# A change to a kernel

A Trainium2 kernel in Tile. Each change is traced through the code before it is run; then its result is given, and at the end why.

## The inputs

From the reference program:

~~~python
D_MODEL = 1024
BATCH = 1
SEQ = 256
DEPTH = 1
N_META = 16
BLOCK = 128
D_FF = 2816
EPS = 1e-6
NEG_INF = -1e30
MLA_HEADS = 8
MLA_Q_RANK = 256
MLA_KV_RANK = 128
MLA_NOPE_DIM = 64
MLA_ROPE_DIM = 32
MLA_QK_DIM = MLA_NOPE_DIM + MLA_ROPE_DIM
MLA_V_DIM = 64
ROPE_THETA = 10000.0
FOX_HEADS = 8
FOX_HEAD_DIM = 64
D_MIX = MLA_HEADS * MLA_V_DIM + FOX_HEADS * FOX_HEAD_DIM
IN_SPLITS = (MLA_Q_RANK, MLA_KV_RANK, MLA_ROPE_DIM, 3 * FOX_HEADS * FOX_HEAD_DIM, FOX_HEADS)
D_IN = sum(IN_SPLITS)
HG_HEADS = 8
HG_DK = 128
HG_DV = D_MODEL // HG_HEADS
HG_KW = HG_HEADS * HG_DK
HG_VW = HG_HEADS * HG_DV
HG_CHUNK = 32
CONV_WIDTH = D_MODEL
CONV_K = 31
IN_SIZES = (HG_KW, HG_KW, HG_VW, HG_VW, CONV_WIDTH, CONV_WIDTH, D_MODEL, D_MODEL)
IN_SPLITS_2 = tuple(int(s) for s in np.cumsum(IN_SIZES)[:-1])
N_IN = sum(IN_SIZES)
PEER_HEADS = 8
PEER_NKEYS = 128
PEER_EXPERTS = PEER_NKEYS * PEER_NKEYS
PEER_DQ = 256
PEER_TOPK = 16
PEER_BLOCK = 128
_drawn_inputs = setup_inputs
def setup_inputs(seed=0):
    out = dict(first_inputs(seed))
    for name, value in second_inputs(seed + 1).items():
        if name != "x":
            out[name + "_2"] = value
    return out
def setup_inputs(seed=0):
    import zlib
    import numpy as np
    out = dict(_drawn_inputs(seed))
    spreads = {}
    factors = {'g_ffn1': 5.328,
     'g_mix': 5.182,
     'g_cq': 8.0,
     'g_ckv': 8.0,
     'g_q_mla': 8.0,
     'g_k_mla': 8.0,
     'g_q_fox': 8.0,
     'g_k_fox': 8.0,
     'g_ffn2': 6.301,
     'ada_b_2': 3.912,
     'norm1_g_2': 8.0,
     'hg_norm_g_2': 45.881,
     'conv_b_2': 64.0,
     'conv_ln_g_2': 64.0,
     'conv_ln_b_2': 64.0,
     'norm2_g_2': 59.456,
     'final_g_2': 7.932}
    for name, (base, spread) in spreads.items():
        noise = np.random.default_rng([zlib.crc32(name.encode()), seed]).standard_normal(out[name].shape)
        drawn = base * np.exp(spread * noise) if base else spread * noise
        out[name] = jnp.asarray(drawn.astype(out[name].dtype))
    for name, factor in factors.items():
        out[name] = (out[name] * factor).astype(out[name].dtype)
    return out
~~~

## The kernel

This version passes the check below. Parts that the changes do not touch are left out, as marked.

~~~python
import math
from contextlib import ExitStack, contextmanager
import numpy as np
import concourse.bass as bass
import concourse.tile as tile
from concourse import mybir
from concourse._compat import with_exitstack
F32 = mybir.dt.float32
F32R = mybir.dt.float32r
BF16 = mybir.dt.bfloat16
U32 = mybir.dt.uint32
AF = mybir.ActivationFunctionType
ALU = mybir.AluOpType
AX = mybir.AxisListType
PSUM = bass.MemoryType.PSUM
EPS = 1e-6
NEG = -1e30
NM = 16
S = 256
T1 = NM + S
KC = 8
NF = 22
NH = 8
KEYS = 128
TOPK = 16
POOL_TAPS = 5
COLS = [
    ("g_ffn1", 8), ("g_mix", 8), ("g_ffn2", 8), ("norm1_g", 8), ("norm2_g", 8), ("hg_g", 8),
    ("conv_b", 8), ("ln_g", 8), ("ln_b", 8), ("final_g", 8), ("lb0", 8), ("lb1", 8), ("c", 8),
    ("ada_b", 48), ("g_cq", 2), ("g_ckv", 1), ("gq", 1), ("gk", 1), ("gks", 1), ("gqf", 1), ("gkf", 1),
    ("b_f", 1), ("conv_w", 248),
]
COL = {}
_o = 0
for _n, _w in COLS:
    COL[_n] = (_o, _w)
    _o += _w
NCOL = _o
@with_exitstack
def two_blocks(ctx: ExitStack, tc: tile.TileContext, A, out):
    nc = tc.nc
    act, vec, pool, pe = nc.scalar, nc.vector, nc.gpsimd, nc.tensor
    const = ctx.enter_context(tc.tile_pool(name="const", bufs=1))
    cols = const.tile([128, NCOL], F32, name="cols")
    nc.sync.dma_start(out=cols, in_=A["cols"])
    ident = const.tile([128, 128], F32, name="ident")
    ones = const.tile([128, 128], F32, name="ones")
    vec.memset(ones, 1.0)
    eps = const.tile([128, 1], F32, name="eps")
    vec.memset(eps, EPS)
    def col(name, k=0, p0=0, p1=128):
        o = COL[name][0] + k
        return cols[p0:p1, o:o + 1]
    xp = ctx.enter_context(tc.tile_pool(name="x", bufs=1))
    dram = ctx.enter_context(tc.tile_pool(name="hd", bufs=1, space=bass.MemoryType.DRAM))
    hs = ExitStack()
    hp = hs.enter_context(tc.tile_pool(name="h", bufs=1, side="right"))
    stages = ExitStack()
    sm = hs.enter_context(tc.tile_pool(name="sm", bufs=2, side="right"))
    wp = ctx.enter_context(tc.tile_pool(name="w", bufs=3))
    wx = stages.enter_context(tc.tile_pool(name="wx", bufs=1))
    streamed = [0]
    banks = []
    @contextmanager
    def psum(**tags):
        with tc.tile_pool(name="ps", bufs=1, space=PSUM) as p:
            banks.append((p, tags))
            yield
            banks.pop()
    def bank(name):
        p, tags = banks[-1]
        t = p.tile([128, 512], F32, name=name, tag=name, bufs=tags[name])
        return t
    def weights(ap, n=1024, e=None, parts=1, four=True):
        p = wx if four and streamed[0] % 4 == 3 else wp
        streamed[0] += 1
        raw = p.tile([128, 1024], F32, name="wraw")
        hi = p.tile([128, 1024], F32R, name="whi")
        lo = p.tile([128, 1024], F32R, name="wlo")
        for i in range(parts):
            c = slice(i * n // parts, (i + 1) * n // parts)
            nc.sync.dma_start(out=raw[:, c], in_=ap[:, c])
            act.copy(hi[:, c], raw[:, c])
            (e or vec).tensor_sub(lo[:, c], raw[:, c], hi[:, c])
        return hi, lo
    def mm3(o, wh, wl, xh, xl, first, last):
        pe.matmul(o, lhsT=wh, rhs=xh, start=first, stop=False)
        pe.matmul(o, lhsT=wh, rhs=xl, start=False, stop=False)
        pe.matmul(o, lhsT=wl, rhs=xh, start=False, stop=last)
    def project(o, w, xs, n=KC, t0=0, t1=None):
        hi, lo = w
        for k in range(n):
            c = slice(k * 128, (k + 1) * 128)
            xh, xl = xs[k]
            mm3(o, hi[:, c], lo[:, c], xh[:, t0:t1], xl[:, t0:t1], k == 0, k == n - 1)
    def rstd_of(o, ssum, n):
        act.activation(o, ssum, AF.Sqrt, bias=eps[:o.shape[0]], scale=1.0 / n)
        vec.reciprocal(o, o)
    def rstd_full(p, acc, n, T, name, b="sum"):
        s = bank(b)
        tc.keep_in_program_order(pe.matmul(s[:, :T], lhsT=ones, rhs=acc, start=True, stop=True))
        r = p.tile([128, T], F32, name=name, bufs=1)
        rstd_of(r, s[:, :T], n)
        return r
    def sum_squares(p, xs, T, e=None):
        e = e or pool
        acc = p.tile([128, T], F32, name="ss_acc", bufs=1)
        for k, x in enumerate(xs):
            sq = acc if k == 0 else p.tile([128, T], F32, name="ss_sq", bufs=2)
            if e is pool:
                pool.tensor_mul(sq, x, x)
            else:
                act.activation(sq, x, AF.Square)
            if k:
                e.tensor_add(acc, acc, sq)
        return acc
    def split_scaled(p, xs, gains, T, nm="x"):
        res = []
        for k, x in enumerate(xs):
            hi = p.tile([128, T1], F32R, name=f"{nm}h{k}", bufs=1)
            lo = p.tile([128, T1], F32R, name=f"{nm}l{k}", bufs=1)
            act.activation(hi[:, :T], x, AF.Copy, scale=gains[k])
            vec.scalar_tensor_tensor(lo[:, :T], x, gains[k], hi[:, :T], op0=ALU.mult, op1=ALU.subtract)
            res.append((hi, lo))
        return res
    def split(p, x, T, nm, bufs=1):
        hi = p.tile([x.shape[0], T], F32R, name=nm + "h", bufs=bufs)
        lo = p.tile([x.shape[0], T], F32R, name=nm + "l", bufs=bufs)
        act.copy(hi, x)
        vec.tensor_sub(lo, x, hi)
        return hi, lo
    rows = hp.tile([8, 12, 128], F32R, name="rows")
    first = weights(A["w1_gu"][0], parts=2)
    h = []
    for k in range(KC):
        t = hp.tile([128, T1], F32, name=f"h{k}")
        nc.sync.dma_start(out=t, in_=A["x"][k])
        h.append(t)
    nc.sync.dma_start(out=ident, in_=A["ident"])
    def ffn(xs, T, gname, wgu, wd, g0, g1, wg=None):
        with tc.tile_pool(name="ffn", bufs=2) as p, psum(mm=6, sum=1, ada=1):
# ... lines 142 to 146 left out
            def gate_up(f):
                res = []
                for e2 in range(2):
                    w = wg if wg and 2 * f + e2 == 0 else weights(wgu[2 * f + e2])
                    o = bank("mm")
                    project(o[:, :T], w, x3, t1=T)
                    res.append(o)
                return res
            ahead = [gate_up(0), gate_up(1)]
            r = rstd_full(sm, ss, 1024, T, "rstd")
            if wg:
                raw = p.tile([8, 12, 128], F32, name="raw", bufs=1)
                nc.sync.dma_start(out=raw, in_=A["rows"])
                pool.tensor_copy(rows, raw)
            for f in range(NF):
                pg, pu = ahead.pop(0)
                g = p.tile([128, T], F32, name="g")
                vec.tensor_mul(g, pg[:, :T], r)
                act.activation(g, g, AF.Silu)
                if f + 2 < NF:
                    ahead.append(gate_up(f + 2))
                u = p.tile([128, T], F32, name="u")
                vec.tensor_mul(u, pu[:, :T], r)
                vec.tensor_mul(u, u, g)
                a3.append(split(p, u, T, f"a{f}"))
                if f % 7 < rate:
                    next(side)
            tc.keep_in_program_order(act.activation(dry, eps, AF.Sqrt))
            for d in range(KC):
                for _ in range(2):
                    next(side, None)
                o = bank("mm")
                for n, (c0, nk) in enumerate(((0, 8), (8, 8), (16, 6))):
                    hi, lo = weights(wd[d, :, c0 * 128:(c0 + nk) * 128], nk * 128)
# ... lines 181 to 185 left out
    def mixer():
        es = ExitStack()
        p = es.enter_context(tc.tile_pool(name="mix", bufs=1))
        pw = es.enter_context(tc.tile_pool(name="mixw", bufs=2))
        es.enter_context(psum(mm=2, sum=1, sc=2, pt=1, pm=1, po=1))
        rope = p.tile([128, 2, T1], F32, name="rope")
        nc.sync.dma_start(out=rope, in_=A["rope"])
        masks = p.tile([128, 128 + NM + T1], F32, name="masks")
        nc.sync.dma_start(out=masks, in_=A["masks"])
        sel = p.tile([128, 12, 8], F32, name="sel")
        nc.sync.dma_start(out=sel, in_=A["sel"])
        es.enter_context(tc.manual_schedule(engines={mybir.EngineType.PE}))
        x3 = split_scaled(xp, h, [col("g_mix", k) for k in range(KC)], T1)
        ss = sum_squares(sm, h, T1)
        def win(i, t0, n, b="mm", ks=range(KC), o=None, w=None):
            o = o or bank(b)
            hi, lo = w or weights(A["w_in"][i], e=vec if i < 4 else pool)
            for k in ks:
                c = slice(k * 128, (k + 1) * 128)
                mm3(o[:, :n], hi[:, c], lo[:, c], x3[k][0][:, t0:t0 + n], x3[k][1][:, t0:t0 + n], k == 0, k == KC - 1)
            return o
        def by_token(src, name):
            o = bank("sum")
            for i in range(2):
                pe.transpose(o[:, 8 * i:8 * i + 8], src[:, i * 128:(i + 1) * 128], ident[:8, :8])
            t = p.tile([128, 2, 8], F32, name=name)
            vec.tensor_copy(t, o[:, :16].rearrange("p (a b) -> p a b", a=2))
            return t
        def head_rstd(o, n, T, name):
            q = p.tile([8, T1], F32, name=name)
            rstd_of(q[:, :T], o[:8, :T], n)
            return q[:, :T]
        eps2 = p.tile([128, 1], F32, name="eps2")
        vec.memset(eps2, EPS * EPS)
        guard = p.tile([128, 8], F32, name="guard")
# ... lines 221 to 224 left out
        rx = r[:, NM:]
        cqo.append(win(1, NM, S))
        ckvo = win(2, 0, T1, "sc")
        misc = win(3, 0, T1, "sc")
        for c in range(2):
            t = p.tile([128, S], F32, name=f"cq{c}")
            vec.tensor_mul(t, cqo[c][:, :S], rx)
            cq.append(t)
            hi, lo = (p.tile([128, S], F32R, name=f"cq{c}{n}") for n in "hl")
            act.activation(hi, t, AF.Copy, scale=col("g_cq", c))
            vec.scalar_tensor_tensor(lo, t, col("g_cq", c), hi, op0=ALU.mult, op1=ALU.subtract)
            cq3.append((hi, lo))
        ckv = p.tile([128, T1], F32, name="ckv")
        vec.tensor_mul(ckv, ckvo[:, :T1], r)
        sq_cq = sum_squares(pw, cq, S, vec)
        sq_ckv = pw.tile([128, T1], F32, name="ksq", bufs=3)
        act.activation(sq_ckv, ckv, AF.Square)
        kpe = p.tile([128, T1], F32, name="kpe")
        vec.tensor_mul(kpe[64:96], misc[64:96, :T1], r[64:96])
        kps = p.tile([128, T1], F32, name="kps")
        vec.tensor_mul(kps[64:96], misc[32:64, :T1], r[32:64])
        fl = p.tile([8, T1], F32, name="fl")
        vec.tensor_mul(fl, misc[0:8, :T1], r[0:8])
        FK, FQ, FV = [], [], [p.tile([128, 512], F32, name=f"FV{i}") for i in range(3)]
        fsq = {}
        def fox(dst, i, t0, T, nm):
            c = len(dst)
            o = bank("mm")
            w = weights(A["w_in"][i], e=pool)
            win(i, t0, T, ks=range(4), o=o, w=w)
            yield
            win(i, t0, T, ks=range(4, 8), o=o, w=w)
            dst.append(p.tile([128, T], F32, name=f"{nm}{c}"))
            vec.tensor_mul(dst[c], o[:, :T], r[:, t0:])
            t = p.tile([128, T1], F32, name=f"sq{c}")
            act.activation(t[:, :T], dst[c], AF.Square)
            fsq[nm, c] = t
            yield
        def foxes():
            for c in range(4):
                yield from fox(FK, 4 + c, 0, T1, "fk")
            for c in range(4):
                yield from fox(FQ, 8 + c, NM, S, "fq")
        parts = foxes()
        def step(n):
            for _ in range(n):
                next(parts)
        def sum_fox(nm, T):
            o = bank("sum")
            for c in range(4):
                pe.matmul(o[:8, :T], lhsT=sel[:, 8 + c], rhs=fsq[nm, c][:, :T], start=c == 0, stop=c == 3)
            return o
        step(1)
        rk_ = rstd_full(pw, sq_ckv, 128, T1, "rstd_ckv", "po")
        vec.scalar_tensor_tensor(ckv, ckv, col("g_ckv"), rk_, op0=ALU.mult, op1=ALU.mult)
        ckh, ckl = split(p, ckv, T1, "ckv")
        rot = p.tile([128, T1], F32, name="rot")
        vec.scalar_tensor_tensor(rot[64:96], kpe[64:96], col("gk", 0, 64, 96), rope[64:96, 0], op0=ALU.mult, op1=ALU.mult)
        vec.scalar_tensor_tensor(kps[64:96], kps[64:96], col("gks", 0, 64, 96), rope[64:96, 1], op0=ALU.mult, op1=ALU.mult)
        vec.tensor_add(rot[64:96], rot[64:96], kps[64:96])
        kpq = p.tile([128, T1], F32, name="kpq")
        pool.memset(kpq, 0.0)
        pool.tensor_mul(kpq[64:96], kpe[64:96], kpe[64:96])
        step(4)
        K = [p.tile([96, T1], F32, name=f"K{q}") for q in range(NH)]
        wkv = weights(A["w_ukv"], e=pool)
        ksq = []
        for c in range(4):
            o = bank("mm" if c % 2 else "sc")
            cs = slice(c * 128, (c + 1) * 128)
            mm3(o[:, :T1], wkv[0][:, cs], wkv[1][:, cs], ckh, ckl, True, True)
            t = pw.tile([128, T1], F32, name="ksq", bufs=3)
            act.activation(t, o[:, :T1], AF.Square)
            ksq.append(t)
            act.activation(K[2 * c][0:64], o[0:64, :T1], AF.Copy, scale=col("gk", 0, 0, 64))
            vec.tensor_scalar(K[2 * c + 1][0:64], o[64:128, :T1], col("gk", 0, 0, 64), None, op0=ALU.mult)
            if c == 1:
                ksum = bank("pt")
                pe.matmul(ksum[:8, :T1], lhsT=ones[:, :8], rhs=kpq, start=True, stop=False)
            if c == 2:
                for n in range(2):
                    pe.matmul(ksum[:8, :T1], lhsT=sel[:, 8 + n], rhs=ksq[n], start=False, stop=False)
        V = []
        for i, t0 in enumerate((NM, NM + 128, 0)):
            o = bank("mm" if i == 1 else "sc")
            mm3(o, ckh[:, t0:t0 + 128], ckl[:, t0:t0 + 128], wkv[0][:, 512:], wkv[1][:, 512:], True, True)
            t = p.tile([128, 512], F32, name=f"V{i}")
            if i < 2:
                act.copy(t, o)
            else:
                pool.memset(t, 0.0)
                act.copy(t[:NM], o[:NM])
            V.append(t)
        for n in range(2, 4):
            pe.matmul(ksum[:8, :T1], lhsT=sel[:, 8 + n], rhs=ksq[n], start=False, stop=n == 3)
        rk = split(p, head_rstd(ksum, 96, T1, "rk"), T1, "rk")
        step(3)
        vec.tensor_scalar(fl, fl, col("b_f", 0, 0, 8), None, op0=ALU.add)
        e = p.tile([8, T1], F32, name="fe")
        tc.keep_in_program_order(act.activation(e, fl, AF.Abs))
        act.activation(e, e, AF.Exp, scale=-1.0)
        act.activation(e, e, AF.Ln, bias=1.0)
        tc.keep_in_program_order(act.activation(dry, eps, AF.Sqrt))
        cum = [p.tile([8, S + T1], F32, name=f"cum{i}") for i in range(2)]
        for t in cum:
            pool.memset(t[:, :S], 0.0)
        vec.scalar_tensor_tensor(cum[0][:, S:], fl, 0.0, e, op0=ALU.min, op1=ALU.subtract)
        def run_sum():
            s = 1
            while s < T1:
                tc.keep_in_program_order(pool.tensor_add(cum[1][:, S:], cum[0][:, S:], cum[0][:, S - s:S - s + T1]))
                cum.reverse()
                s *= 2
                yield
        summing = run_sum()
        def add_more(n):
            for _ in range(n):
                next(summing, None)
        gg = p.tile([128, 1], F32, name="gg")
        vec.tensor_mul(gg, col("gqf"), col("gkf"))
        def scale_key(q):
            o = bank("pt" if q % 2 else "po")
            for n in range(2):
                pe.matmul(o[0:96, :T1], lhsT=rows[:, q, 0:96], rhs=rk[n], start=n == 0, stop=n == 1)
            vec.tensor_mul(K[q][0:64], K[q][0:64], o[0:64, :T1])
            vec.tensor_mul(K[q][64:96], rot[64:96], o[64:96, :T1])
        def scale_fox(c):
            o = bank("sum")
            for n in range(2):
                pe.matmul(o[:, :T1], lhsT=rows[:, 8 + c], rhs=rfk[n], start=n == 0, stop=n == 1)
            vec.scalar_tensor_tensor(FK[c], FK[c], gg, o[:, :T1], op0=ALU.mult, op1=ALU.mult)
        Q = []
        qsqs = []
        qsum = bank("pm")
        pe.matmul(qsum[:8, :S], lhsT=guard[:, :8], rhs=sq_cq, start=True, stop=False)
        def sum_q(q0, q1):
            for q in range(q0, q1):
                pe.matmul(qsum[:8, :S], lhsT=sel[0:96, q], rhs=qsqs[q], start=False, stop=q == NH - 1)
        for g in range(2):
            wh, wl = weights(A["w_uq"][g], e=pool)
            for q4 in range(4):
                q = 4 * g + q4
                o = bank("sc")
                for c in range(2):
                    cs = slice((q4 * 2 + c) * 128, (q4 * 2 + c + 1) * 128)
                    mm3(o[:, :S], wh[:, cs], wl[:, cs], cq3[c][0], cq3[c][1], c == 0, c == 1)
                t = pw.tile([96, S], F32, name="qsq", bufs=4)
                act.activation(t, o[0:96, :S], AF.Square)
                qsqs.append(t)
                qt = p.tile([96, S], F32, name=f"Q{q}")
                vec.scalar_tensor_tensor(qt, o[0:96, :S], col("gq", 0, 0, 96), rope[0:96, 0, NM:], op0=ALU.mult, op1=ALU.mult)
                t = pw.tile([96, S], F32, name="qsw")
                vec.scalar_tensor_tensor(t[64:96], o[96:128, :S], col("gq", 0, 96, 128), rope[96:128, 1, NM:], op0=ALU.mult, op1=ALU.mult)
                pool.tensor_add(qt[64:96], qt[64:96], t[64:96])
                Q.append(qt)
                if q == 1:
                    rfk = split(p, head_rstd(sum_fox("fk", T1), 64, T1, "rfk"), T1, "rfk")
# ... lines 382 to 392 left out
        PM = [p.tile([128, S], F32, name=f"PM{i}") for i in range(2)]
# ... lines 394 to 397 left out
        def decay(q):
# ... lines 399 to 401 left out
            add = pw.tile([128, n0 + T1], F32, name="decay", bufs=4)
# ... lines 403 to 410 left out
        def attend(n, qT, kT, rr, forget=False):
            q = n % 8
            add = decays.pop(q) if forget else masks
            sc = bank("sc")
            for i, c0, w in blocks:
                pe.matmul(sc[:, c0:c0 + w], lhsT=qT[:, i * 128:(i + 1) * 128], rhs=kT[:, :w], start=True, stop=True)
            P = pw.tile([128, n0 + T1], F32, name="P", bufs=4)
            mn = pw.tile([128, 2], F32, name="mn", bufs=4)
            sums = pw.tile([128, 2], F32, name="sums", bufs=4)
            for i, c0, w in blocks:
                x = P[:, c0:c0 + w]
                vec.tensor_tensor_reduce(x, sc[:, c0:c0 + w], add[:, c0:c0 + w], rr[:, i, q:q + 1], -NEG * 1e8,
                                         op0=ALU.add, op1=ALU.min, accum_out=mn[:, i:i + 1])
                act.activation(x, x, AF.Exp, scale=-1.0, bias=mn[:, i:i + 1], accum_out=sums[:, i:i + 1])
# ... lines 425 to 429 left out
        def turn(n):
            P = probs.pop(n)
# ... lines 432 to 434 left out
            pe.transpose(pt[:, 256:384], P[:, n0 + NM + 128:], ident)
            pm = bank("pm")
            pe.transpose(pm[:NM, 0:128], P[:, 0:NM], ident)
            pe.transpose(pm[:NM, 128:256], P[:, n0:n0 + NM], ident)
            PT = pw.tile([128, 384], F32, name="PT", bufs=3)
            act.copy(PT, pt[:, :384])
            act.copy(PM[n % 2][:NM], pm[:NM, :S])
            turned[n] = PT
        def weigh(c, vv):
            po = bank("po")
            for j in range(3):
                for e2 in range(2):
                    n = 2 * c + e2
                    vc = n % 8 * 64
                    ob = po[64 * e2:64 * e2 + 64]
                    PT = turned[n]
                    if j == 0:
# ... lines 452 to 456 left out
            if c < 4:
                o3.append(split(p, po[:, :S], S, f"o{c}"))
            else:
                hi, lo = (xp.tile([128, T1], F32R, name=f"x{n}{c}")[:, :S] for n in "hl")
                act.copy(hi, po[:, :S])
                vec.tensor_sub(lo, po[:, :S], hi)
                o3.append((hi, lo))
        pool.memset(FV[2], 0.0)
        def fox_values():
            def turn_values(c, t):
                o = bank("mm")
                for i in range(2):
                    pe.transpose(o[:, i * 128:(i + 1) * 128], t[:, NM + i * 128:NM + (i + 1) * 128], ident)
                pe.transpose(o[:NM, 256:384], t[:, :NM], ident)
                cs = slice(c * 128, (c + 1) * 128)
                act.copy(FV[0][:, cs], o[:, 0:128])
                act.copy(FV[1][:, cs], o[:, 128:256])
                act.copy(FV[2][:NM, cs], o[:NM, 256:384])
            t = None
            for c in range(4):
                o = bank("mm")
                w = weights(A["w_in"][12 + c], e=pool)
                win(12 + c, 0, T1, ks=range(4), o=o, w=w)
                if c:
                    turn_values(c - 1, t)
                yield
                win(12 + c, 0, T1, ks=range(4, 8), o=o, w=w)
                t = pw.tile([128, T1], F32, name="fvT")
                vec.tensor_mul(t, o[:, :T1], r)
                yield
            turn_values(3, t)
        def mla(n):
            attend(n, Q[n], K[n], rq_t)
        def forgetful(n):
            c, b = (n - 8) // 2, 64 * (n % 2)
            attend(n, FQ[c][b:b + 64], FK[c][b:b + 64], rfq_t, True)
        def rms_by_token(t, e, scale, mult, name):
            t = by_token(t, name)
            act.activation(t, t, AF.Sqrt, bias=e, scale=scale)
            vec.tensor_scalar(t, t, mult, None, op0=ALU.mult)
            i = p.tile([128, 2, 8], F32, name=name + "i")
            vec.reciprocal(i, t)
            return t, i
        sums = [p.tile([8, S], F32, name=f"{n}_sum") for n in ("q", "fq")]
        act.copy(sums[0], qsum[:8, :S])
# ... lines 502 to 509 left out
        mla(1)
        next(filler)
        add_more(1)
        mla(2)
        scale_fox(0)
        next(filler)
        add_more(2)
        cum3 = []
        wo = []
        def out_part(d, b, ks):
            if ks[0] == 0:
                wo.append((bank(b), weights(A["w_out"][d], e=pool if d in (1, 3) else vec)))
            o, (hi, lo) = wo[d]
            for k in ks:
                c = slice(k * 128, (k + 1) * 128)
                mm3(o[:, :S], hi[:, c], lo[:, c], o3[k][0], o3[k][1], k == 0, k == KC - 1)
            if ks[-1] == KC - 1:
                vec.tensor_add(hx[d], hx[d], o[:, :S])
        hx = [t[:, NM:] for t in h]
        for n in range(16):
            c = n // 2
            turn(n)
            if n == 3:
                cum = cum[0][:, S:]
                cum3 += [p.tile([8, T1], F32R, name=f"cum{n}") for n in "hl"]
# ... lines 535 to 542 left out
            if n < 8 and n != 6:
                next(filler, None)
            elif n == 8:
                out_part(0, "mm", range(0, 2))
            elif n == 9:
                out_part(0, "", range(2, 4))
            elif n == 10:
                out_part(1, "mm", range(0, 2))
            elif n == 11:
                out_part(1, "", range(2, 4))
# ... lines 553 to 566 left out
        for d in range(3):
            out_part(d, "", range(7, 8))
        for d, b in ((3, "pm"), (4, "mm"), (5, "po"), (6, "pt"), (7, "pm")):
            out_part(d, b, range(0, 8))
        es.close()
    def ada_parts(p, g0, g1):
        def finish(g, acc):
            o = bank("ada")
            for j in range(4):
                pe.matmul(o[:, j * 128:(j + 1) * 128], lhsT=acc[:, j * 128:(j + 1) * 128], rhs=ones, start=True, stop=True)
            c0 = COL["ada_b"][0] + 4 * g
            vec.tensor_add(ada[:, 4 * g:4 * g + 4], o.rearrange("p (a b) -> p a b", a=4)[:, :, 0], cols[:, c0:c0 + 4])
        prev = None
        for g in range(g0, g1):
            acc = p.tile([128, 512], F32, name="ada_acc", bufs=2)
            for k in range(KC):
                w = p.tile([128, 512], F32, name="ada_w", bufs=4)
                nc.sync.dma_start(out=w, in_=A["ada_w"][k * 128:(k + 1) * 128, g * 512:(g + 1) * 512])
                if k == 0:
                    act.activation(acc, w, AF.Copy, scale=sc[:, 0:1])
                else:
                    act.activation(w, w, AF.Copy, scale=sc[:, k:k + 1])
                    pool.tensor_add(acc, acc, w)
                if k == 3 and prev:
                    finish(*prev)
                if k % 2:
                    yield
            prev = (g, acc)
        yield
        finish(*prev)
    def gain_of(p, g0, gname):
        G = p.tile([128, KC], F32, name="gain", bufs=1)
        c0 = COL[gname][0]
        vec.tensor_scalar(G, ada[:, g0:g0 + 8], 1.0, None, op0=ALU.add)
        vec.tensor_mul(G, G, cols[:, c0:c0 + 8])
        return G
    def affine(p, xs, G, s0, r, T, nm, pt=None):
        pt = pt or sm
        res = []
        for k in range(KC):
            t = pt.tile([128, T], F32, name="aff")
            vec.scalar_tensor_tensor(t, xs[k], G[:, k:k + 1], r, op0=ALU.mult, op1=ALU.mult)
            hi = p.tile([128, T1], F32R, name=f"{nm}h{k}", bufs=1)[:, :T]
            lo = p.tile([128, T1], F32R, name=f"{nm}l{k}", bufs=1)[:, :T]
            sh = ada[:, s0 + k:s0 + k + 1]
            act.activation(hi, t, AF.Identity, bias=sh)
            vec.scalar_tensor_tensor(lo, t, sh, hi, op0=ALU.add, op1=ALU.subtract)
            res.append((hi, lo))
        return res
    def affine_raw(xs, G, s0):
        both = gp.tile([128, KC, 2, S + 2], F32R, name="raw", tag="gates")
        sh = ada[:, s0:s0 + 8, None].to_broadcast([128, KC, 2])
        act.copy(both[:, :, 0, S:], sh)
        vec.tensor_sub(both[:, :, 1, S:], sh, both[:, :, 0, S:])
        res = []
        for k in range(KC):
            hi, lo = both[:, k, 0], both[:, k, 1]
            act.activation(hi[:, :S], xs[k], AF.Copy, scale=G[:, k:k + 1])
            vec.scalar_tensor_tensor(lo[:, :S], xs[k], G[:, k:k + 1], hi[:, :S], op0=ALU.mult, op1=ALU.subtract)
            res.append((hi, lo))
        return res
    def from_raw(t, o, r, c):
        vec.tensor_copy(c, o[:, S:S + 1])
        vec.tensor_mul(t, o[:, :S], r)
        act.activation(t, t, AF.Identity, bias=c)
    def gated_mix():
        es = ExitStack()
        p = es.enter_context(tc.tile_pool(name="gm", bufs=1))
        pw = es.enter_context(tc.tile_pool(name="gmw", bufs=2))
        es.enter_context(psum(mm=3, lev=2, sum=1, po=1, osum=1))
        sel = p.tile([128, 12, 8], F32, name="sel")
        nc.sync.dma_start(out=sel, in_=A["sel"])
        lev = p.tile([128, 8, 128], U32, name="lev")
        nc.sync.dma_start(out=lev, in_=A["lev"])
        es.enter_context(tc.manual_schedule(engines={mybir.EngineType.PE}))
        raws = []
        def z(i):
            if raws and raws[0][0] == i:
                _, o, c = raws.pop(0)
                t = pw.tile([128, S], F32, name="zr", bufs=3)
                from_raw(t, o, r, c)
                return t
            o = bank("mm")[:, :S]
            hi, lo = weights(A["w_in_2"][i], e=pool)
            for k in range(KC):
                c = slice(k * 128, (k + 1) * 128)
                mm3(o, hi[:, c], lo[:, c], x3[k][0], x3[k][1], k == 0, k == KC - 1)
                yield
            return o
        W = 31
        cv = []
        oa = []
        glus = []
        csum = p.tile([128, S], F32, name="csum")
        def taps_of(c):
            glu = glus[c]
            y = p.tile([128, S], F32, name=f"cv{c}")
            y2 = pw.tile([128, S], F32, name="cv_odd")
            y3 = pw.tile([128, S], F32, name="cv_pool")
# ... lines 666 to 670 left out
            for j in range(2, n):
# ... lines 672 to 674 left out
                if j % 4 == 1 and n <= i < W - 1:
                    t = pw.tile([128, S], F32, name="cv_tap")
                    act.activation(t, glu[:, i:i + S], AF.Copy, scale=cols[:, w0 + i:w0 + i + 1])
                    pool.tensor_add(y3, y3, t)
                yield
            vec.tensor_add(y, y, y2)
            vec.tensor_add(y, y, y3)
            if c == 0:
                pool.tensor_copy(csum, y)
            else:
                pool.tensor_add(csum, csum, y)
            cv.append(y)
        def conv():
            for c in range(KC):
                yield from taps_of(c)
        taps = conv()
        def tap(n):
            for _ in range(n):
                next(taps, None)
        def gates_of(q):
            zi = yield from z(18 + 3 * q)
            vT = pw.tile([128, S], F32, name="vT")
            act.copy(vT, zi)
            zf = yield from z(16 + 3 * q)
            f = pw.tile([128, S], F32, name="f", bufs=3)
            act.activation(f, zf, AF.Sigmoid)
            act.activation(f, f, AF.Identity, scale=lb[:, 1, q:q + 1], bias=lb[:, 0, q:q + 1])
            kd = pw.tile([128, S], F32, name="kd", bufs=3)
            act.activation(kd, f, AF.Identity, scale=-1.0, bias=1.0)
            zq = yield from z(17 + 3 * q)
            qq = pw.tile([128, S], F32, name="qq", bufs=3)
            act.copy(qq, zq)
            qd = pw.tile([128, S], F32, name="qd", bufs=3)
            pool.tensor_mul(qd, qq, f)
            ca = yield from z(q)
            o = bank("sum")
            for i in range(2):
                pe.transpose(o[:, i * 128:(i + 1) * 128], vT[:, i * 128:(i + 1) * 128], ident)
            vv = pw.tile([128, S], F32, name="vv", bufs=3)
            act.copy(vv, o[:, :S])
            sc = pw.tile([128, 384], F32, name="sc", bufs=3)
            pool.memset(sc, 0.0)
            cb = yield from z(8 + q)
            g = pw.tile([128, S], F32, name="sig")
            act.activation(g, cb, AF.Sigmoid)
            glu = p.tile([128, W - 1 + S], F32, name=f"glu{q}")
            pool.memset(glu[:, :W - 1], 0.0)
            vec.tensor_mul(glu[:, W - 1:], ca, g)
            glus.append(glu)
            return f, kd, qq, qd, vv, sc
        def recurrence(f, kd, qq, qd, vv, sc):
            diag = sc.rearrange("p (a b) -> p a b", a=3)[:, 0:3:2]
            tot = f
            for L in range(9):
                a = qq if L == 0 else qd
                B = 1 if L == 0 else 1 << (L - 1)
# ... lines 731 to 737 left out
                if 1 <= L < 8:
# ... lines 739 to 744 left out
                    if L < 7:
                        nt = pw.tile([128, n], F32, name=f"tot{L}")
# ... lines 747 to 750 left out
                else:
                    act.copy(sc[:, 128:256], o[:, :128])
                tap(2 if L % 4 == 2 else 1)
                yield
        sig = []
        def sigmoid_times(q):
            o = yield from z(40 + q)
            g = pw.tile([128, S], F32, name="sig")
            act.activation(g, o, AF.Sigmoid)
            t = p.tile([128, S], F32, name=f"zg{q}", tag=f"oa{q}h")
            vec.tensor_mul(t, g, o)
            sig.append(t)
        def steps(it, n):
            for _ in range(n):
                try:
                    next(it)
                except StopIteration as end:
                    return end.value
        def both(its):
            for it in its:
                yield from it
        ss = sum_squares(sm, hx, S, vec)
        raw = affine_raw(hx, G1, 0)
        rc = p.tile([128, 4], F32, name="rc")
        for n, i in enumerate((18, 16, 17, 0)):
            o = bank("mm" if n < 2 else "lev")
            project(o[:, :S + 2], weights(A["w_in_2"][i], e=pool), raw, t1=S + 2)
            raws.append((i, o, rc[:, n:n + 1]))
            if n == 0:
                r = rstd_full(sm, ss, 1024, S, "rstd")
# ... lines 781 to 783 left out
        def end_head():
            pe.matmul(osum[:8, :S], lhsT=sel[:, len(oa) - 1], rhs=sq, start=len(oa) == 1, stop=len(oa) == NH)
        cur = steps(gates_of(0), 99)
        for q in range(NH):
# ... lines 788 to 793 left out
            nxt = nxt or steps(it, 99)
            vv, sc = cur[4:]
            ob = bank("po")
            pe.matmul(ob[:, :S], lhsT=vv[:, 0:128], rhs=sc[:, 0:S], start=True, stop=False)
            pe.matmul(ob[:, 128:S], lhsT=vv[:, 128:256], rhs=sc[:, S:], start=False, stop=True)
            x = p.tile([128, S], F32, name=f"oa{q}")
            act.copy(x, ob[:, :S])
            sq = pw.tile([128, S], F32, name="osq")
            act.activation(sq, x, AF.Square)
            oa.append(x)
            cur = nxt
        for n in range(5, NH):
            steps(sigmoid_times(n), 99)
            if n == 5:
                end_head()
                ro = p.tile([8, S], F32, name="ro")
                rstd_of(ro, osum[:8, :S], 128)
                rp = [pw.tile([128, S], F32R, name="osq")[:8] for _ in range(2)]
# ... lines 812 to 815 left out
        gates = gp.tile([128, 16, S + 2], F32, name="gates", tag="gates")
        gates = [gates[:, i, :S] for i in range(16)]
        for i in range(16):
            o = steps(z(48 + i), 99)
            act.activation(gates[i], o, AF.Sigmoid)
            if i < NH:
                o = bank("po")
                for n in range(2):
                    pe.matmul(o[:, :S], lhsT=rows[:, i], rhs=rp[n], start=n == 0, stop=n == 1)
                vec.scalar_tensor_tensor(oa[i], oa[i], col("hg_g", i), o[:, :S], op0=ALU.mult, op1=ALU.mult)
                vec.tensor_mul(oa[i], oa[i], sig[i])
                oa3.append(split(p, oa[i], S, f"oa{i}"))
            tap(6)
        for _ in taps:
            pass
        def heads_out(d):
            o = bank("mm")
            project(o[:, :S], weights(A["w_a"][d], e=pool), oa3)
            vec.tensor_mul(gates[d], gates[d], o[:, :S])
# ... lines 835 to 837 left out
        mean = p.tile([128, S], F32, name="mean")
        vec.tensor_scalar(mean, o[:, :S], 1.0 / 1024, None, op0=ALU.mult)
        for c in range(KC):
            vec.tensor_sub(cv[c], cv[c], mean)
            t = csum if c == 0 else pw.tile([128, S], F32, name="sig")
# ... lines 843 to 849 left out
        rr = p.tile([128, S], F32, name="rstd_cv")
# ... lines 851 to 854 left out
        for c in range(KC):
            vec.scalar_tensor_tensor(cv[c], cv[c], col("ln_g", c), rr, op0=ALU.mult, op1=ALU.mult)
            g = pw.tile([128, S], F32, name="sig")
            act.activation(g, cv[c], AF.Sigmoid, bias=col("ln_b", c))
            vec.scalar_tensor_tensor(cv[c], cv[c], col("ln_b", c), g, op0=ALU.add, op1=ALU.mult)
            cv3.append(split(p, cv[c], S, f"cv{c}"))
        m3 = []
        for d in range(KC):
            o = bank("mm")
            project(o[:, :S], weights(A["w_b"][d], e=pool if d % 2 else vec), cv3)
            vec.tensor_mul(gates[8 + d], gates[8 + d], o[:, :S])
            vec.tensor_add(gates[d], gates[d], gates[8 + d])
            hi = xp.tile([128, T1], F32R, name=f"xh{d}", bufs=1)[:, :S]
            lo = xp.tile([128, T1], F32R, name=f"xl{d}", bufs=1)[:, :S]
            act.copy(hi, gates[d])
            vec.tensor_sub(lo, gates[d], hi)
            m3.append((hi, lo))
        for d in range(KC):
            o = bank("mm")
            project(o[:, :S], weights(A["w_out_2"][d]), m3)
            vec.scalar_tensor_tensor(hx[d], o[:, :S], ada[:, 16 + d:17 + d], hx[d], op0=ALU.mult, op1=ALU.add)
        es.close()
    def experts(hx):
        NEGL = -3.0e38
        DIRECT = 22
        PACE = 2
        es = ExitStack()
        es.enter_context(psum(y0=1, y1=1, y2=1, y3=1, mm=2, sc=2))
        def wt(ap, e=None):
            return weights(ap, e=e, four=False)
        qp = es.enter_context(tc.tile_pool(name="qp", bufs=2))
        qt = [qp.tile([128, 2, S], F32, name="pair") for n in range(2)]
        tc.keep_in_program_order(act.activation(dry, eps, AF.Sqrt))
        ss = sum_squares(sm, hx, S, vec)
        hd = dram.tile([128, KC, S], F32, name="hd")
        for k in range(KC):
            nc.sync.dma_start(out=hd[:, k], in_=hx[k])
        G = gain_of(sm, 32, "norm2_g")
        raw = affine_raw(hx, G, 24)
        rp = []
        for n in range(4):
            o = bank(f"y{n}")
            project(o[:, :S + 2], wt(A["peer_wq"][n], pool), raw, t1=S + 2)
            rp.append(o)
            if n == 0:
                o = bank("mm")
                tc.keep_in_program_order(pe.matmul(o[:, :S], lhsT=ones, rhs=ss, start=True, stop=True))
                r = sm.tile([128, S], F32, name="rstd", bufs=1)
                rstd_of(r, o[:, :S], 1024)
        u3 = affine(xp, hx, G, 24, r, S, "x")
        rc = sm.tile([128, 4], F32, name="rc", bufs=1)
# ... lines 906 to 908 left out
        p = es.enter_context(tc.tile_pool(name="ex", bufs=1))
        iota = p.tile([128, 128], F32, name="iota")
        nc.sync.dma_start(out=iota, in_=A["iota"])
        acts = p.tile([128, KEYS, S], F32, name="acts")
        tabs = [p.tile([128, S], F32, name=n) for n in ("slot_i", "slot_j", "slot_g")]
        pv = es.enter_context(tc.tile_pool(name="exv", bufs=1))
        zb = pv.tile([128, 512], BF16, name="zb")
        vec.memset(zb, 0.0)
        et = ExitStack()
        pt = et.enter_context(tc.tile_pool(name="ext", bufs=2))
        gt = [pt.tile([128, NH], F32, name=f"gs{i}", bufs=1) for i in range(2)]
        st = [[pt.tile([128, NH, TOPK], F32, name=f"{n}{i}", bufs=1) for n in ("ei", "ej", "eg")] for i in range(2)]
        for q in range(NH):
            qs = qt[q] if q < 2 else qp.tile([128, 2, S], F32, name="pair")
            for e2 in range(2 if q > 1 else 0):
                o = bank("mm")
                project(o[:, :S], wt(A["peer_wq"][2 * q + e2], pool), u3, t1=S)
                act.copy(qs[:, e2], o[:, :S])
            kt = pt.tile([128, 2, KEYS], F32, name="keys", bufs=1)
            nc.sync.dma_start(out=kt, in_=A["peer_keys"][q])
            for i in range(2):
                o = bank("sc")
                for e2 in range(2):
                    pe.matmul(o[:, e2 * 128:(e2 + 1) * 128], lhsT=qs[:, e2, i * 128:(i + 1) * 128], rhs=kt[:, e2], start=True, stop=True)
                sc = acts[:, KEYS - 16 + i * NH + q].rearrange("p (a b) -> p a b", a=2)
                act.copy(sc, o[:, :S].rearrange("p (a b) -> p a b", a=2))
        for i in range(2):
            for q in range(NH):
                sc = acts[:, KEYS - 16 + i * NH + q].rearrange("p (a b) -> p a b", a=2)
                best = pt.tile([128, 2, TOPK], F32, name="best", bufs=1)
                idx = pt.tile([128, 2, TOPK], U32, name="idx", bufs=1)
                for e2 in range(2):
                    x = sc[:, e2]
                    vec.max(out=best[:, e2, 0:8], in_=x)
                    vec.max_index(out=idx[:, e2, 0:8], in_max=best[:, e2, 0:8], in_values=x)
# ... lines 944 to 946 left out
                idf = pt.tile([128, 2, TOPK], F32, name="idf", bufs=1)
                vec.tensor_copy(idf, idx)
                cand = pt.tile([128, TOPK, TOPK], F32, name="cand", bufs=1)
# ... lines 950 to 953 left out
                pos = pt.tile([128, TOPK], U32, name="pos", bufs=1)
# ... lines 955 to 959 left out
                ab = pt.tile([128, 2, TOPK], U32, name="ab", bufs=1)
                vec.tensor_scalar(ab[:, 0], pos, 4, None, op0=ALU.logical_shift_right)
                vec.tensor_scalar(ab[:, 1], pos, 15, None, op0=ALU.bitwise_and)
                abf = pt.tile([128, 2, TOPK], F32, name="abf", bufs=1)
                vec.tensor_copy(abf, ab)
                for e2 in range(2):
                    eq = pt.tile([128, TOPK, TOPK], F32, name="cand", bufs=1)
# ... lines 967 to 970 left out
        def expert_acts(m, e):
            o = bank("mm")
            for e2 in range(2):
                hi, lo = wt(A["peer_u"][2 * m + e2], e)
                for k in range(KC):
                    c = slice(k * 128, (k + 1) * 128)
                    mm3(o[:, e2 * S:(e2 + 1) * S], hi[:, c], lo[:, c], u3[k][0], u3[k][1], k == 0, k == KC - 1)
            return o.rearrange("p (a b) -> p a b", a=2)
        def softmaxes():
            for i in range(2):
# ... lines 981 to 988 left out
                for n in range(3):
                    o = bank("sc")
                    pe.transpose(o[:, :128], st[i][n].rearrange("p a b -> p (a b)"), ident)
                    vec.tensor_copy(tabs[n][:, i * 128:(i + 1) * 128], o[:, :128])
        def gates(t4, n):
            o = bank("sc")
            ts = slice(4 * t4, 4 * t4 + 4)
            oi = pg.tile([128, 4, 128], F32, name="oi", bufs=2)
            oj = pg.tile([128, 4, 128], F32, name="oj", bufs=2)
# ... lines 998 to 1010 left out
        for m in range(KEYS // 2):
            if m == DIRECT:
# ... lines 1013 to 1015 left out
                pg = eg.enter_context(tc.tile_pool(name="exg", bufs=2))
            o = expert_acts(m, pool)
            a = acts[:, 2 * m:2 * m + 2]
            if done:
                t = qp.tile([128, 2, S], F32, name="pair")
# ... lines 1021 to 1034 left out
        def weighed(i):
            return wt(A["peer_v"][i]), split(pv, acts[:, i], S, "ga", bufs=3)
        def add(w, d, last=False):
            (hi, lo), (ah, al) = w
            c = slice(d * 128, (d + 1) * 128)
            mm3(y[d // 2][:, (d % 2) * S:(d % 2 + 1) * S], hi[:, c], lo[:, c], ah, al, False, last)
# ... lines 1041 to 1050 left out
        pf = es.enter_context(tc.tile_pool(name="exf", bufs=1))
        hf = pf.tile([128, KC, S], F32, name="hf")
        nc.sync.dma_start(out=hf, in_=hd)
        tc.keep_in_program_order(act.activation(dry, eps, AF.Sqrt))
        sr, sqs = (qp.tile([128, 2, S], F32, name="pair") for _ in range(2))
        s_, r = sr[:, 0], sr[:, 1]
        for d in range(KC):
# ... lines 1058 to 1061 left out
            if 0 < d < KC - 1:
                vec.tensor_add(s_, s_, sq)
        o = bank("mm")
        pe.matmul(o[:, :S], lhsT=ones, rhs=s_, start=True, stop=False)
        pe.matmul(o[:, :S], lhsT=ones, rhs=sq, start=False, stop=True)
# ... lines 1067 to 1078 left out
    ada = const.tile([128, 48], F32, name="ada")
    dry = const.tile([128, 1], F32, name="dry")
    sc = const.tile([128, KC], F32, name="silu_c")
    act.activation(sc, cols[:, COL["c"][0]:COL["c"][0] + KC], AF.Silu)
    ffn(h, T1, "g_ffn1", A["w1_gu"], A["w1_d"], 0, 7, first)
    l0, l1 = (cols[:, COL[n][0]:COL[n][0] + 8] for n in ("lb0", "lb1"))
    lt = const.tile([128, 4, 8], F32, name="lbt")
# ... lines 1086 to 1091 left out
    lb = const.tile([128, 2, 8], F32, name="lb")
# ... lines 1093 to 1096 left out
    gp = hs.enter_context(tc.tile_pool(name="gp", bufs=1, side="right"))
# ... lines 1098 to 1101 left out
def _tiles(w):
    k, f = w.shape
    return np.ascontiguousarray(w.reshape(k // 128, 128, f // 128, 128).transpose(2, 1, 0, 3)).reshape(f // 128, 128, k)
def _cols(v):
    return v.reshape(-1, 128).T
def host(inp):
    f32 = np.float32
    g = {k: np.asarray(v) for k, v in inp.items()}
    for k in list(g):
        if k not in ("x", "meta_tokens", "c_2", "lb_logits_2", "final_g_2"):
            g[k] = g[k][0]
    A = {}
# ... lines 1114 to 1116 left out
    def ffn(nm):
        gu = np.stack([_tiles(g[nm + "_gate"]), _tiles(g[nm + "_up"])], axis=1)
        A[nm + "_gu"] = gu.reshape(2 * NF, 128, 1024)
        A[nm + "_d"] = _tiles(g[nm + "_down"])
# ... lines 1121 to 1135 left out
    def put(name, a, p0=0):
        o, n = COL[name]
        cols[p0:p0 + a.shape[0], o:o + n] = a
# ... lines 1139 to 1153 left out
    put("gqf", np.tile(g["g_q_fox"], 2)[:, None])
    put("gkf", np.tile(g["g_k_fox"], 2)[:, None])
# ... lines 1156 to 1192 left out
    for b in (1, 2, 4, 8, 16, 32, 64):
        lev.append((s // (2 * b) == t // (2 * b)) & (s % (2 * b) < b) & (t % (2 * b) >= b))
    A["lev"] = np.stack(lev, axis=1).astype(np.uint32)
    A["iota"] = np.tile(np.arange(128, dtype=f32)[None], (128, 1))
# ... lines 1197 to 1199 left out
    A["peer_v"] = np.ascontiguousarray(g["peer_v_2"]).reshape(KEYS, 128, 1024)
    return A
def kernel(**inputs):
    import concourse.bacc as bacc
# ... lines 1204 to 1207 left out
    for name, a in arrays.items():
        feed[f"in_{name}_dram"] = a
        A[name] = nc.dram_tensor(f"in_{name}_dram", a.shape, mybir.dt.from_np(a.dtype), kind="ExternalInput").ap()
    o = nc.dram_tensor("out_0_dram", (128, KC, S), F32, kind="ExternalOutput").ap()
# ... lines 1212 to 1216 left out
~~~

## The check

Each version is built for the chip and then run in the instruction-level simulator with its race detector on. The run must end, and the outputs must be finite and agree with the reference within bounds. A version can fail by a data race, a semaphore race, a deadlock, NaN or inf, wrong values, a read of memory that it has not written, or a refusal by the build. The simulator fills memory that was never written with NaN and refuses most reads of bytes that still belong to an earlier tile. Tile gives a tile its slot at its first write; tiles of one tag take their slots in the order in which the code first writes them, while other ready work may be reordered; a deadlock over slots is found when the kernel is built.

## Change 1, to the kernel above

~~~diff
--- before.py
+++ after.py
@@ -60,17 +60,18 @@
     wp = ctx.enter_context(tc.tile_pool(name="w", bufs=3))
     wx = stages.enter_context(tc.tile_pool(name="wx", bufs=1))
     streamed = [0]
+    ps = ctx.enter_context(tc.tile_pool(name="ps", bufs=1, space=PSUM))
     banks = []
     @contextmanager
     def psum(**tags):
-        with tc.tile_pool(name="ps", bufs=1, space=PSUM) as p:
-            banks.append((p, tags))
-            yield
-            banks.pop()
+        ids = iter(range(8))
+        banks.append({name: [next(ids) for _ in range(n)] for name, n in tags.items()})
+        yield
+        banks.pop()
     def bank(name):
-        p, tags = banks[-1]
-        t = p.tile([128, 512], F32, name=name, tag=name, bufs=tags[name])
-        return t
+        ids = banks[-1][name]
+        ids.append(ids.pop(0))
+        return ps.tile([128, 512], F32, name=name, tag=f"bank{ids[-1]}")
     def weights(ap, n=1024, e=None, parts=1, four=True):
         p = wx if four and streamed[0] % 4 == 3 else wp
         streamed[0] += 1
~~~

### Trace

1. The diff has three parts.
- New line `ps = ctx.enter_context(tc.tile_pool(name="ps", bufs=1, space=PSUM))`: one PSUM pool that lives for the whole kernel.
- `psum(**tags)`: opens no pool. It gives each name a list of ids from `iter(range(8))`, restarting at 0 in each context.
- `bank(name)`: rotates the name's list and returns a `[128, 512]` F32 tile with tag `bank{id}` and the pool's `bufs=1`.

No SBUF tile, shape, engine or instruction changes, and no semaphore is written by hand.

2. Do the ids run out? `ffn` asks for 6+1+1 = 8, `mixer` 2+1+2+1+1+1 = 8, `gated_mix` 3+2+1+1+1 = 8, `experts` 1+1+1+1+2+2 = 8. `next(ids)` is called exactly eight times per context, so no `StopIteration` arises.

3. Does PSUM hold the pool? The tags are `bank0` to `bank7`, one slot each. A tile is 512 × 4 = 2048 bytes per partition, and 8 × 2048 = 16384 bytes. The Trainium skill, "PSUM — Partial Sum Buffer", gives 8 banks of 2 KiB per partition, which is 16384 bytes. The fit is exact, with 0 bytes spare. A second PSUM pool would overflow it; every printed PSUM tile comes from `bank`, and each earlier context already filled all eight banks.

4. Does the rotation work? In `ffn`, `mm` holds [0,1,2,3,4,5]. `ids.append(ids.pop(0))` makes it [1,2,3,4,5,0] and `ids[-1]` is 0. Later calls give 1, 2, 3, 4, 5, 0. A one-entry list such as `sum` = [6] always yields 6. Allocation j of a name with n slots now waits for the release of allocation j−n. Before, it could take any free slot of the tag. The question for each multi-slot name is whether allocation j−n is still read by something that depends on allocation j.

5. `ffn`, `mm=6`. `gate_up(f)` takes banks 2f mod 6 and (2f+1) mod 6: f=0 gets 0,1; f=1 gets 2,3; f=2 gets 4,5; f=3 gets 0,1. `gate_up(f + 2)` is issued in trip f and reuses the banks of f−1, whose `pg` and `pu` were both read in trip f−1. At f=10, `gate_up(12)` takes 0,1, last held by f=9. The last, `gate_up(21)`, takes 42 mod 6 = 0 and 1, held by f=18 and read in trip 18. `r` comes from bank 6 and depends on no `mm` tile. The d loop continues at allocation 44, bank 2, long free. The end of that loop is left out.

6. `mixer`, first part: `mm` = [0,1], `sum` = [2], `sc` = [3,4], `pt` 5, `pm` 6, `po` 7. The two `cqo` tiles take 0 and 1, `ckvo` 3 and `misc` 4. All four are read by the `vec.tensor_mul` lines before `step(1)`. Each `fox` tile is open across one `yield`. After `step(1)` and `step(4)`, five steps are done: fk0 (bank 0) and fk1 (bank 1) are finished, and fk2 is half accumulated in bank 0.

7. The loop `for c in range(4)` follows, with `o = bank("mm" if c % 2 else "sc")`. At c=0, `sc` gives bank 3. At c=1, `mm` rotates to bank 1, last held by fk1, which is released. At c=2, `sc` gives bank 4. At c=3, `mm` rotates to bank 0, whose slot fk2 still holds. In the earlier version this allocation could take the slot that c=1 released, since both tiles shared tag `mm` with two slots.

8. The parity needs checking, because lines 221 to 224 are left out. `cqo.append(win(1, NM, S))` is the last `mm` allocation before fk0. Whatever the count before, fk2, c=1 and c=3 are three consecutive `mm` allocations: between `step(4)` and c=3 the only other bank calls are `sc` and `ksum = bank("pt")`. With two ids, fk2 and c=3 always share a tag. The step count is also fixed: each `fox` yields twice, so step 5 is the first `yield` of c=2, directly after `win(i, t0, T, ks=range(4), o=o, w=w)`.

9. When is fk2 released? Its remaining writes are `win(i, t0, T, ks=range(4, 8), o=o, w=w)` and its last read is `vec.tensor_mul(dst[c], o[:, :T], r[:, t0:])`. Both are traced at `step(3)`, after the V loop and after `rk = split(...)`. The c=3 tile gets its slot at its first write, `mm3(o[:, :T1], wkv[0][:, cs], ...)`, and that slot is free only after fk2's release.

10. Can the scheduler move fk2's second half ahead? `mixer` runs under `tc.manual_schedule(engines={mybir.EngineType.PE})`, entered before `split_scaled`. What it enforces is not printed and the Trainium skill does not say; its name, together with hand-interleaved steps, points to the PE keeping the written order. The Trainium skill, "TensorE: Matmul & The Clock Gate", states that matmuls start and end in program order, only LDWEIGHTS being pulled ahead. Under written order the chain is: the c=3 matmul needs `bank0`; `bank0` needs fk2's release; the release needs fk2's k=4..7 matmuls; those stand behind the c=3 matmul on the PE. That is a cycle. No data edge ties fk2's second half to c=3, so the cycle closes only through the PE order.

11. Could the outcome be corrupted values rather than a cycle? That would need c=3's `start=True` matmul to land in fk2's bank while fk2 is live. Two live tiles of a one-slot tag cannot hold the slot together, so the allocation waits, and a deadlock over slots is found at build.

12. Remaining places. In the V loop, i=1 takes `mm` bank 1 after c=1, which is free. In `fox_values`, the open tile for c alternates with `turn_values(c - 1, t)`; the order is o0, o1, turn0, o2, turn1. o2 follows o1, already read by `vec.tensor_mul(t, o[:, :T1], r)`, and turn1 follows turn0, so these close. In `gated_mix`, raws 18 and 16 take `mm` 0 and 1 and `lev` takes 3 and 4; they are read in `gates_of(0)` before the next `z` allocations reach them. Later interleaving passes through `recurrence`, which is partly left out. In `experts`, `y0` to `y3` have one id each and `mm` tiles are read after their own matmuls in the printed lines.

13. Across contexts, `bank0` to `bank7` are reused, and the pool-close boundary is replaced by the per-tag release. Each context's tiles are read inside that context, so the next one's first writes wait on finished work. Stale written-bits do not matter where groups open with `start=True`; the zeroing of `y` is left out and unchanged.

14. Weighing. The id counts and space close. The fault is the `bank("mm")` call at c=3 in `mixer`, which is pinned to the slot of the open fk2 accumulation while the PE order holds fk2's remainder behind it. It depends on no timing and should surface at build, before any simulated access. The open doubts are whether `manual_schedule` really pins the PE order, and whether the earlier slot choice was free. The forecast is a deadlock over slots.

Verdict before the run: it deadlocks (chance of passing: 12 in 100).

### Result

The version deadlocked.

~~~text
DeadlockException: Deadlock detected!
Tile wraw_3595 (needed by I-3598, InstDMACopy from kernel.py::83) is waiting for a slot of tag 'wraw' (without tag= or offset=, a tile's tag is its name) of pool 'wx' (bufs=1); all of that tag's slots are held by wraw_3309.
Tile whi_3310 (needed by I-3313, InstTensorCopy from kernel.py::84) is waiting for a slot of tag 'whi' (without tag= or offset=, a tile's tag is its name) of pool 'wx' (bufs=1); all of that tag's slots are held by whi_3073.
Tile whi_3230 (needed by I-3233, InstTensorCopy from kernel.py::84) is waiting for a slot of tag 'whi' (without tag= or offset=, a tile's tag is its name) of pool 'w' (bufs=3); all of that tag's slots are held by whi_3047, whi_3160, whi_3209.
Tile wraw_3466 (needed by I-3469, InstDMACopy from kernel.py::83) is waiting for a slot of tag 'wraw' (without tag= or offset=, a tile's tag is its name) of pool 'w' (bufs=3); all of that tag's slots are held by wraw_3229, wraw_3364, wraw_3390.
Tile mm_3106 (needed by I-3107, InstMatmult from kernel.py::88) is waiting for a slot of tag 'bank0' of pool 'ps' (bufs=1); all of that tag's slots are held by mm_3045.
If the tiles on a line above must be live at the same time, raise bufs= for their tag or give some of them another tag.
  line 1213, in kernel: with tile.TileContext(nc) as tc:
~~~

## Trying a fix

Steps 7 to 10 found it: `mm_3106` is the K loop's c=3 tile and `mm_3045` is fk2, holding `bank0` (`bufs=1`). The rotation in `bank` caused it. Until `step(3)`, only `bank1` is usable; moving c=3 alone would pin V's i=1 instead, so both move to `sc`.

~~~diff
--- before.py
+++ after.py
@@ -292,5 +292,5 @@
         ksq = []
         for c in range(4):
-            o = bank("mm" if c % 2 else "sc")
+            o = bank("mm" if c == 1 else "sc")
             cs = slice(c * 128, (c + 1) * 128)
             mm3(o[:, :T1], wkv[0][:, cs], wkv[1][:, cs], ckh, ckl, True, True)
@@ -308,5 +308,5 @@
         V = []
         for i, t0 in enumerate((NM, NM + 128, 0)):
-            o = bank("mm" if i == 1 else "sc")
+            o = bank("sc")
             mm3(o, ckh[:, t0:t0 + 128], ckl[:, t0:t0 + 128], wkv[0][:, 512:], wkv[1][:, 512:], True, True)
             t = p.tile([128, 512], F32, name=f"V{i}")
~~~

After fk2 the only `mm` tile before `step(3)` is c=1, in `bank1`. The `sc` sequence from c=0 becomes 3, 4, 3, 4, 3, 4, and each predecessor is read without later PE work. Two `mm` calls fewer leave fk3 on `bank0`, so later parity is unchanged. The eight banks stay exactly filled. The main risk is another pinned tile in left-out parts of the attention loop or `recurrence`, hidden by this deadlock; passing is still the likelier outcome. Chance of passing: 77 in 100.

The patched version passed the check.

The run confirms that the build no longer deadlocks and the outputs agree; the patched version was not run on a chip. The patch cures the fault and keeps the single pool and its rotation. It gives up a spare bank: six tiles from c=0 through V now alternate over two `sc` banks, each waiting for the reads of the tile two before it. Neither hunk was tested alone. No other printed place shows the slip.

## Why change 1 failed

The deciding rule comes from the code and the message: with one slot per tag, a tile waits for the release of exactly the tile that the rotation names, even if another bank of that name is free. Before the change, tag `mm` had two interchangeable slots, so c=3 could take the one that c=1 had released while the third `fk` tile stayed open. After the change c=3 waits for that open tile, whose second half the code writes behind c=3's matmuls on the PE; with the PE in written order the wait cannot end.

On a chip. The build stops while the instructions are being ordered, so no program exists and nothing reaches a chip.

The trace in hindsight. Step 7 decided it, finding that c=3 rotates to the bank that the third `fk` tile still holds; steps 8 and 9 hold too, on the parity and the late release. Step 6 took the first `cqo` bank from left-out lines; step 8 removed that dependence for the verdict. Step 10 inferred from a name what `manual_schedule` enforces: the deadlock supports the inference, though the message does not name the PE order. The doubt about free slot choice in the earlier version is settled by that version passing with the same lines. Steps 12 and 13 rested partly on left-out lines and named no second fault; the patched version's pass showed none.

To carry over. When a multi-slot PSUM tag is replaced by a fixed rotation over one-slot tags, list each name's allocations in written order. Check whether allocation j lands on a tile whose last write or read must come after j's own work, such as an accumulation left open across a `yield` that finishes later on the PE. After moving one allocation to another name, list them again, since every later one of the old name shifts.
